# Two layers: gated convolution, latent attention, each followed by product-key experts

A Trainium2 kernel in raw Bass, and a series of changes to it. Each change is traced through the code, then its result is given.

The sync engine streams weight panels into a four-slot ring `raw`; ScalarE copies each panel to `w_hi`, VectorE or GpSimd forms the remainder in `w_lo`, and TensorE sums three products per block into the PSUM banks of `PAN`, which VectorE or ScalarE empties. The conditioning vector is loaded into `crow` on all partitions and ScalarE applies SiLU in place; VectorE's `ada_row` multiplies it with rows in the `ada` slots and accumulates into `ada_sum`, and `modulation` adds the bias and writes `n` columns of `mod`. The eight PSUM banks of 512 fp32 columns are shared over time under the names `PAN`, `STAT`, `SC`, `TR`, `OV`, `YB`, `GB` and `BC`. The engines are ordered by counting semaphores such as `s_silu`, `rms_ready`, `pan_done` and `sq_summed`, and dependent VectorE steps by `drain`.

## The inputs

The reference program's inputs, by name, type and shape:

~~~text
x: float32 [1, 256, 1024]
c: float32 [1, 1024]
positions: int32 [1, 256]
tok_norm: float32 [2, 1024]
ch_norm: float32 [2, 1024]
ada_w: float32 [2, 1024, 6144]
ada_b: float32 [2, 6144]
conv_in_w: float32 [1, 1024, 3072]
conv_w: float32 [1, 3, 1024]
conv_out_w: float32 [1, 1024, 1024]
mla_in_w: float32 [1, 1024, 704]
q_a_norm: float32 [1, 384]
kv_a_norm: float32 [1, 256]
q_b_w: float32 [1, 384, 1536]
kv_b_w: float32 [1, 256, 2048]
q_norm: float32 [1, 192]
k_norm: float32 [1, 192]
mla_out_w: float32 [1, 1024, 1024]
peer_q_w: float32 [2, 1024, 2048]
peer_subkeys: float32 [2, 8, 2, 128, 128]
peer_u: float32 [2, 16384, 1024]
peer_v: float32 [2, 16384, 1024]
~~~

## The kernel

This version passes the check below. Parts that the changes do not touch are left out, as marked.

~~~python
from contextlib import ExitStack
import numpy as np
import concourse.bass as bass
from concourse import mybir
F32 = mybir.dt.float32
F32R = mybir.dt.float32r
BF16 = mybir.dt.bfloat16
F16 = mybir.dt.float16
U32 = mybir.dt.uint32
I32 = mybir.dt.int32
ALU = mybir.AluOpType
ACT = mybir.ActivationFunctionType
AX = mybir.AxisListType
P = 128
D = 1024
KB = D // P
T = 256
TT = T // P
HEADS = 8
Q_LORA, KV_LORA, ROPE, NOPE, VH = 384, 256, 64, 128, 128
HALF_ROPE = ROPE // 2
QB, KVB = Q_LORA // P, KV_LORA // P
KEYS, TOPK = 128, 16
PAIRS = 2 * HEADS
SEL = HEADS * TOPK
EPS = 1e-6
QK_HEAD = NOPE + ROPE
RAW = 4
HI, LO = 4, 2
HI_LEAD = HI - 1
ADA = 4
ADA_FIRST = 40
QUART = KEYS // 4
AHEAD = QUART
GT = 16
DUP = 4
STEPS = ((0, 1), (2,), (3, 4), (5,))
QUAD = 4
CANDS = 64
CAND_ROWS = ((0, 0, 1, 16), (16, 1, 3, 8), (40, 4, 4, 4), (56, 8, 8, 1))
G_SCALE = 2.0 ** 14
NEG = -3.0e38
C_ID, C_ONE, C_MASK = 0, 128, 256
C_HEAD = 640
C_GROUP = C_HEAD + 15
C_FIRST = C_GROUP + 12
C_SPREAD = C_FIRST + 8
C_FREQ = C_SPREAD + 2 * P
C_N = C_FREQ + 1
V_TOK, V_CH, V_ADAB, V_CONV, V_QA, V_KVA, V_QN, V_KN = 0, 16, 32, 128, 152, 155, 157, 160
V_N = 164
STAGES = [("conv_in", 24), ("conv_out", 8), ("sel0", 24), ("ahead0", 24), ("mix0", 192), ("last0", 32),
# ... lines 53 to 63 left out
WIDTHS = {BASE["q_b"] + _j: 2 * Q_LORA for _j in range(6)} | {BASE["k_b"] + _j: 2 * KV_LORA for _j in range(4)}
TWO_PI = 2.0 * np.pi
# ... lines 66 to 68 left out
ROUND = 12582912.0
def program(nc, xT_in, c_in, pos_in, vec_in, con_in, ada_in, pan_in, key_in, iota_in, u_in, v_in, out):
    ctx = ExitStack()
    with ctx:
        def sb(name, shape, dt=F32):
            return ctx.enter_context(nc.sbuf_tensor(name, shape, dt))
        def sem(name):
            return ctx.enter_context(nc.semaphore(name))
# ... lines 77 to 102 left out
        wt_hi = sb("wt_hi", [P, 2, 2 * T], F32R)
        wt_lo = sb("wt_lo", [P, 2, 2 * T], F32R)
        zero = sb("zero", [P, P], F32R)
        warm_to = sb("warm_to", [P, 1])
        act32 = ring_g[:, 0:2048]
        s_sb = ring_g[:, 2048:3200].rearrange("p (e n) -> p e n", e=3)
        pT = ring_g[:, 3200:3968].rearrange("p (e n) -> p e n", e=2)
        cosb = ring_g[:, 3584:3840]
        sinb = ring_g[:, 3840:4096]
        rms = ring_g[:, 4096:4608]
        rstd = ring_g[:, 4608:5120]
        q_sb = ring_g[:, 5120:5632].rearrange("p (e n) -> p e n", e=2)
        ang = ring_g[:, 7296:7552]
        tmp = ring_g[:, 7552:7808]
        posi = ring_g[:, 7808:8064].bitcast(I32)
        ada = arena[:, 10240:10240 + ADA * D].rearrange("p (a d) -> p a d", d=D)
        sq = arena[:, 0:2048]
        c_sb = arena[:, 2048:2048 + T]
        u_pad = arena[:, 2560:2560 + T + 2]
        conv_t = arena[:, 3072:3072 + T]
        sq_sum = arena[:, 3328:3328 + T]
        qn = arena[:, 0:2048]
        qr = arena[:, 2048:3072]
        kn = arena[:, 3072:5120]
        kr = arena[:, 5120:6144]
        vv = arena[:, 6144:8192]
        sqn = arena[:, 8192:10240]
        sqr = arena[:, 10240:11264]
        rotq = arena[:, 8192:9216]
        rot = arena[:, 11264:12288]
        sqk = arena[:, 12288:14336]
        sqkr = arena[:, 14336:14848]
        qz = arena[:, 12288:16384]
        kraw = act32[:, 0:512]
        lat = act32[:, 512:512 + 5 * T]
        smax = sb("smax", [P, 3, 2])
        ssum = sb("ssum", [P, 3, 2])
        topv = arena[:, 0:TT * 2 * TOPK]
        work = arena[:, 3072:3072 + 2 * TT * P]
        cand = arena[:, 512:512 + TT * CANDS]
        cwork = arena[:, 1024:1024 + TT * CANDS]
        dec_f = arena[:, 2048:2048 + SEL * QUAD].bitcast(BF16)
        keyx = arena[:, 12288:12288 + TT * SEL].bitcast(BF16)
        row_f = arena[:, 12544:12544 + TT * SEL]
        col_f = arena[:, 12800:12800 + TT * SEL]
        from_f = arena[:, 13056:13056 + TT * SEL]
        iota_w = arena[:, 5120:5120 + KEYS * GT // 2].bitcast(BF16)
        eq = arena[:, 13312:13312 + SEL * TOPK].bitcast(BF16)
        eab = arena[:, 6144:6144 + TT * 2 * SEL]
        esum = arena[:, 6656:6656 + 16]
        top_i = arena[:, 10240:10752].bitcast(U32).rearrange("p (t n) -> p t n", t=TT)
        best_v = arena[:, 10752:11008].rearrange("p (t n) -> p t n", t=TT)
        best_p = arena[:, 11008:11264].bitcast(U32).rearrange("p (t n) -> p t n", t=TT)
        gate = arena[:, 11264:11520].rearrange("p (t n) -> p t n", t=TT)
        dec_u = arena[:, 11520:12032].bitcast(U32).rearrange("p (x n) -> p x n", x=2)
        keys = arena[:, 8192:8192 + PAIRS * KEYS]
        yrow = arena[:, 0:TT * D]
        ps = [ctx.enter_context(nc.psum_tensor(f"bank{b}", [P, 512], F32)) for b in range(8)]
        PAN = ps[0:2]
        STAT = ps[2]
        SC = ps[3:5]
        TR = ps[5:7]
        OV = ps[7]
        YB = ps[2:6]
        GB = ps[6:8]
        BC = [ps[b] for b in (0, 1, 3, 4, 5, 6)]
        ident = con[:, C_ID:C_ID + P]
        ones = con[:, C_ONE:C_ONE + P]
        s_const = sem("constants_landed")
        s_iota = sem("later_constants_landed")
        s_eps = sem("eps_set")
        s_key = sem("subkeys_landed")
        s_out = sem("output_stored")
        s_pos = sem("positions_landed")
        landed = [sem(f"panel_landed{i}") for i in range(RAW)]
        hi_done = sem("panel_hi_ready")
        lo_done = sem("panel_lo_ready")
        pan_done = sem("panel_multiplied")
        evac = {n: sem(f"evacuated_{n}") for n, _ in STAGES}
        ada_landed = [sem(f"ada_landed{i}") for i in range(ADA)]
        ada_used = sem("ada_rows_used")
        ada1_landed = sem("ada1_landed")
        ada1_used = sem("ada1_used")
        ada_seen = sem("ada_slot_seen_free")
        s_silu = sem("silu_c_ready")
        x_ready = sem("x_ready")
        sq_ready = sem("squares_ready")
        sum_ready = sem("square_sums_ready")
        rms_ready = sem("rms_ready")
        sq_block = sem("block_squares_ready")
        sq_summed = sem("square_blocks_summed")
        scaled = sem("x_scaled")
# ... lines 195 to 248 left out
        def ring(stage, j, unroll=0, it=0):
            i = BASE[stage] + j
            step = unroll // RAW * 16
            return i % RAW, i % LO, it * step + 16 * (i // RAW + 1), it * unroll + (i + 1)
        @block.sync
        def _(sp):
            def load(src, index, stage, j, unroll=0, it=0, width=D):
                slot, _, _, n = ring(stage, j, unroll, it)
                sp.wait_ge(lo_done, n)
                sp.dma_start(raw[:, slot, 0:width], src[bass.ds(index, 1), :, 0:width].rearrange("o p n -> p (o n)")
                             ).then_inc(landed[slot], 16)
            def load_panel(stage, j, unroll=0, it=0, width=D):
                load(pan_in, it * unroll + (DENSE[stage] + j), stage, j, unroll, it, width)
            def load_ada(n, row, slot):
                sp.wait_ge(ada_used, n + 1)
                sp.dma_start(ada[:, slot, :], ada_in[bass.ds(row, 1)].rearrange("o p n -> p (o n)")
                             ).then_inc(ada_landed[slot], 16)
            def load_experts(l):
                k0 = KEYS * l
# ... lines 268 to 284 left out
                with sp.Fori(0, 8) as it:
                    for j in range(4):
                        load(v_in, it * 4 + (k0 + 3 * QUART + j), f"last{l}", j, 4, it)
            sp.dma_start(crow[:], c_in.partition_broadcast(P)).then_inc(s_const, 16)
            sp.dma_start(vec[:], vec_in).then_inc(s_const, 16)
            sp.dma_start(xT[:], xT_in).then_inc(s_const, 16)
            sp.dma_start(con[:, 0:C_MASK], con_in[:, 0:C_MASK]).then_inc(s_const, 16)
            for first in (KB, 0):
# ... lines 293 to 327 left out
            sp.wait_ge(x_ready, 4)
            sp.dma_start(out, xT[:]).then_inc(s_out, 16)
            sp.wait_ge(s_out, 16)
        @block.tensor
        def _(pe):
            def product(bank, slots, col0, kb, act0, halves=None):
                for k in range(kb):
                    if halves and k % (KB // 2) == 0:
                        pe.wait_ge(halves[0], halves[1] + 1 + k // (KB // 2))
                    w = slice(col0 + k * P, col0 + (k + 1) * P)
                    a = slice((act0 + k) * T, (act0 + k + 1) * T)
                    pe.matmul(bank, w_hi[:, slots[0], w], act_hi[:, a], start=(k == 0), stop=False)
                    pe.matmul(bank, w_hi[:, slots[0], w], act_lo[:, a], start=False, stop=False)
                    last = pe.matmul(bank, w_lo[:, slots[1], w], act_hi[:, a], start=False, stop=(k == kb - 1))
                return last
            def wait_panel(stage, j, unroll=0, it=0):
                slots = wait_split(stage, j, unroll, it)
                pe.wait_ge(evac[stage], it * unroll + (j + 1))
                return slots
            def full_panel(stage, j, unroll=0, it=0, halves=None):
                slots = wait_panel(stage, j, unroll, it)
                product(PAN[j % 2][:, 0:T], slots, 0, KB, 0, halves).then_inc(pan_done, 1)
            def square_sums(n):
                for t in range(TT):
                    pe.wait_ge(sq_ready, n - 1 + t + 1)
                    for k in range(KB):
                        mm = pe.matmul(STAT[:, t * P:(t + 1) * P], ones, sq[:, t * D + k * P:t * D + (k + 1) * P],
                                       start=(k == 0), stop=(k == KB - 1))
                mm.then_inc(sum_ready, 1)
            def block_square_sum(n):
                pe.wait_ge(sq_summed, n // 2)
                pe.matmul(STAT[:, 0:T], ones, sq_sum, start=True, stop=True).then_inc(sum_ready, 1)
            def wait_split(stage, j, unroll, it):
                slot, lo_slot, _, n = ring(stage, j, unroll, it)
                pe.wait_ge(lo_done, n + RAW)
                return slot, lo_slot
            def u_panel(l, stage, j, unroll, it, nth, bank, halves=None):
                slots = wait_split(stage, j, unroll, it)
                pe.wait_ge(pan_read[l], nth)
                product(bank[:, 0:T], slots, 0, KB, 0, halves).then_inc(pan_done, 1)
            def v_panel(stage, j, unroll, it, par, e):
                slots = wait_split(stage, j, unroll, it)
                for t in range(TT):
                    a = slice(e * T + t * P, e * T + (t + 1) * P)
                    for wt, parts in ((wt_hi, (0, 1)), (wt_lo, (0,))):
                        for v in parts:
                            for n in range(2):
                                mm = pe.matmul(YB[2 * t + n][:], wt[:, par, a], (w_hi, w_lo)[v][:, slots[v], n * 512:(n + 1) * 512],
                                               start=False, stop=False, skip_group_check=True)
                mm.then_inc(pan_done, 1)
# ... lines 378 to 397 left out
            def peer(l):
                block_square_sum(2 * l + 2)
                pe.wait_ge(s_key, 16 * (l + 1))
                def scores(it, h, p):
                    pe.wait_ge(pan_read[l], it * 12 + (3 * h + p + 3))
                    pe.wait_ge(sc_used, it * 8 + (16 * l + 2 * h + p + 1))
                    for t in range(TT):
                        mm = pe.matmul(SC[p][:, t * P:(t + 1) * P], q_sb[:, p, t * P:(t + 1) * P],
                                       keys[:, bass.ds((it * 8 + (2 * h + p)) * KEYS, KEYS)], start=True, stop=True)
                    mm.then_inc(sc_done, 1)
# ... lines 408 to 449 left out
                for t in range(TT):
                    pe.wait_ge((y0_copied, y1_copied)[t], l + 1)
                    for g in range(2):
# ... lines 453 to 457 left out
                        mm.then_inc(yt_done, 1)
            def latent_sums(bank, n, k0, blocks):
                pe.wait_ge(lat_sq, n)
                for k in range(blocks):
                    mm = pe.matmul(bank[:, 0:T], ones, sqn[:, (k0 + k) * T:(k0 + k + 1) * T],
                                   start=(k == 0), stop=(k == blocks - 1))
                mm.then_inc(lat_sum, 1)
            def head_sums(bank, n, nope, rope):
                pe.wait_ge(head_sq, n)
                for h in range(HEADS):
                    pe.matmul(bank[0:HEADS, 0:T], con[:, C_HEAD + 7 - h:C_HEAD + 15 - h], nope[:, h * T:(h + 1) * T],
                              start=(h == 0), stop=False)
                for i, (src, c) in enumerate(rope):
                    mm = pe.matmul(bank[0:HEADS, 0:T], con[:, c:c + HEADS], src, start=False,
                                   stop=(i == len(rope) - 1))
                mm.then_inc(head_sum, 1)
            def attention():
# ... lines 475 to 481 left out
                for j in range(6):
                    slots = wait_panel("q_b", j)
                    product(PAN[j % 2][:, 0:T], slots, 0, QB, 0)
                    product(PAN[j % 2][:, T:2 * T], slots, Q_LORA, QB, 0).then_inc(pan_done, 1)
                pe.wait_ge(act_ready, 2)
                for j in range(4):
                    slots = wait_panel("k_b", j)
                    product(PAN[j % 2][:, 0:T], slots, 0, KVB, QB)
                    product(PAN[j % 2][:, T:2 * T], slots, KV_LORA, KVB, QB).then_inc(pan_done, 1)
                head_sums(OV, 1, sqn, [(sqr[:, (2 * x + i) * T:(2 * x + i + 1) * T], C_GROUP + 4 - 4 * i)
                                       for x in range(2) for i in range(2)])
# ... lines 493 to 573 left out
        def _(act):
            def split_hi(stage, j, unroll=0, it=0):
                slot, _, count, n = ring(stage, j, unroll, it)
                width = D if unroll else WIDTHS.get(BASE[stage] + j, D)
                act.wait_ge(landed[slot], count)
                act.wait_ge(pan_done, n)
                nc.scalar.copy(w_hi[:, slot, 0:width], raw[:, slot, 0:width]).then_inc(hi_done, 1)
            def split_act(n, c0, width):
                act.wait_ge(f32_ready, n)
                nc.scalar.copy(act_hi[:, c0:c0 + width], lat[:, c0:c0 + width]).then_inc(act_hi_ready, 1)
            def warm(func):
                nc.scalar.activation(warm_to[:], eps[:], func)
            def squares(t):
                by_block = lambda a, w: a.rearrange("p (k t) -> p k t", t=w)
                nc.scalar.activation(by_block(sq[:, t * D:(t + 1) * D], P), by_block(xT[:], T)[:, :, t * P:(t + 1) * P],
                                     ACT.Square).then_inc(sq_ready, 1)
            def rms_of(n):
                act.wait_ge(sum_ready, n)
                nc.scalar.activation(rms[:, 0:T], STAT[:, 0:T], ACT.Sqrt, bias=eps[:], scale=1.0 / D
                                     ).then_inc(rms_ready, 1)
            def normalise(n, l, s0):
                for half in range(2):
                    act.wait_ge(scaled, 2 * n - 1 + half)
                    for k in range(half * KB // 2, (half + 1) * KB // 2):
                        c = l * 48 + s0 * KB + k
                        i = nc.scalar.activation(act_hi[:, k * T:(k + 1) * T], act32[:, k * T:(k + 1) * T],
                                                 ACT.Identity, bias=mod[:, c:c + 1])
                    i.then_inc(norm_hi, 1)
            def residual_panels(stage):
                warm(ACT.Sqrt)
                for i in range(KB):
                    act.wait_ge(evac[stage], i + 3)
                    c = slice(i * T, (i + 1) * T)
                    nc.scalar.activation(sq[:, c], xT[:, c], ACT.Square).then_inc(sq_block, 1)
                    if i + HI_LEAD < KB:
                        split_hi(stage, i + HI_LEAD)
            def gelu(l, stage, j, unroll, it, bank, slot):
                act.wait_ge(pan_done, ring(stage, j, unroll, it)[3] + HI)
                nc.scalar.activation(ring_g[:, bass.ds(slot * T, T)], bank[:, 0:T], ACT.Gelu).then_inc(pan_read[l], 1)
            def copy_gates(quarter, par, count, token0):
                act.wait_ge(g_done, count + 2)
                g = arena[:, quarter % 2 * QUART * T:(quarter % 2 + 1) * QUART * T].rearrange("p (a t) -> p a t", t=T)
                nc.scalar.copy(g[:, :, bass.ds(token0, GT)], GB[par][:].rearrange("p (t a) -> p a t", a=QUART)
                               ).then_inc(g_read, 1)
            def copy_first(quarter, count, token0):
                act.wait_ge(g_done, count + 2)
                g = arena[:, quarter % 2 * QUART * T:(quarter % 2 + 1) * QUART * T].rearrange("p (a t) -> p a t", t=T)
                for n in range(2):
                    i = nc.scalar.copy(g[:, :, bass.ds(token0 + n * (GT // 2), GT // 2)],
                                       GB[n][:].rearrange("p (t x a) -> p x a t", x=2, a=QUART)[:, 0])
                i.then_inc(g_first, 1)
            def split_weighted(par, count):
                act.wait_ge(w_mul, count)
                nc.scalar.copy(wt_hi[:, par, :], w32[:]).then_inc(wt_hi_ready, 1)
            def peer(l):
                rms_of(2 * l + 2)
# ... lines 630 to 635 left out
                with act.Fori(0, 2) as it:
                    for h in range(4):
                        for j in range(3):
                            i = 3 * h + j
                            split_hi(f"sel{l}", i + HI_LEAD, 12, it)
                            if j < 2:
                                act.wait_ge(pan_done, ring(f"sel{l}", i, 12, it)[3] + HI)
                                nc.scalar.copy(q_sb[:, j, :], PAN[i % 2][:, 0:T]).then_inc(pan_read[l], 1)
                            else:
                                gelu(l, f"sel{l}", i, 12, it, PAN[i % 2], it * 4 + h)
                def ahead_u(j, unroll=0, it=0):
                    split_hi(f"ahead{l}", j + HI_LEAD, unroll, it)
                    gelu(l, f"ahead{l}", j, unroll, it, PAN[j % 2], it * 4 + (HEADS + j))
# ... lines 649 to 675 left out
                for q in range(3):
                    with act.Fori(0, 8) as it:
                        for s in range(2):
# ... lines 679 to 682 left out
                            split_hi(f"mix{l}", j + 2 + HI_LEAD, 8, it)
                            gelu(l, f"mix{l}", j + 2, 8, it, PAN[1], it * 4 + (2 * s + 1))
                            copy_first(q + 1, it * 2 + (64 * l + 16 * (q + 1) + s + 1), (it * 2 + s) * GT)
                            split_weighted(1 - s, it * 2 + (64 * l + 16 * q + s + 2))
                            split_hi(f"mix{l}", j + 3 + HI_LEAD, 8, it)
                def last_body(it, end):
                    for s in range(2):
                        if not (end and s and l):
                            split_hi(f"last{l}", 2 * s + HI_LEAD, 4, it)
                        if not (end and s):
                            split_weighted(1 - s, it * 2 + (64 * l + 48 + s + 2))
                        if not (end and l):
                            split_hi(f"last{l}", 2 * s + 1 + HI_LEAD, 4, it)
                with act.Fori(0, 7) as it:
                    last_body(it, False)
                last_body(7, True)
                act.wait_ge(pan_done, ring(f"last{l}", 31)[3] + HI)
                for n in range(2):
                    i = nc.scalar.mul(yrow[:, n * 512:(n + 1) * 512], YB[n][:], 1.0 / G_SCALE)
                i.then_inc(y0_copied, 1)
                if l == 0:
                    warm(ACT.Sqrt)
                    for t in range(TT):
                        act.wait_ge(yt_added, 2 * t + 2)
                        squares(t)
            act.sem_inc(g_read, 2)
            act.wait_ge(s_const, 64)
            nc.scalar.activation(crow[:], crow[:], ACT.Silu).then_inc(s_silu, 1)
            for t in range(TT):
                squares(t)
            act.wait_ge(s_eps, 1)
            warm(ACT.Sqrt)
            rms_of(1)
            for j in range(2):
                split_hi("conv_in", j)
            normalise(1, 0, 0)
            split_hi("conv_in", 2)
            with act.Fori(0, 2) as it:
                for b in range(4):
                    for j in range(3):
                        split_hi("conv_in", 3 * b + j + HI_LEAD, 12, it)
            act.wait_ge(conv_gated, 1)
            for half in range(2):
                c = slice(half * D, (half + 1) * D)
                nc.scalar.copy(act_hi[:, c], act32[:, c]).then_inc(conv_hi, 1)
            residual_panels("conv_out")
            peer(0)
            rms_of(3)
            normalise(3, 1, 0)
            for j in range(7):
# ... lines 733 to 736 left out
                if j == 5:
                    act.wait_ge(lat_sum, 1)
                    nc.scalar.activation(rms[:, 0:T], OV[:, 0:T], ACT.Sqrt, bias=eps[:], scale=1.0 / Q_LORA
                                         ).then_inc(lat_rms, 1)
                    act.wait_ge(lat_in, 2)
# ... lines 742 to 754 left out
            for j in range(4):
                split_hi("k_b", j + HI_LEAD)
                if j == 1:
                    act.wait_ge(evac["q_b"], 6 + 2)
                    nc.scalar.activation(sqn, qn, ACT.Square)
                    nc.scalar.activation(sqr, qr, ACT.Square).then_inc(head_sq, 1)
            split_hi("v_b", HI_LEAD)
            act.wait_ge(evac["k_b"], 4 + 2)
            nc.scalar.activation(sqk, kn, ACT.Square)
            nc.scalar.activation(sqkr, kraw, ACT.Square).then_inc(head_sq, 1)
            for i, bank in enumerate((OV, STAT)):
                act.wait_ge(head_sum, i + 1)
                nc.scalar.activation(rms[0:HEADS, i * T:(i + 1) * T], bank[0:HEADS, 0:T], ACT.Sqrt,
                                     bias=eps[0:HEADS], scale=1.0 / QK_HEAD).then_inc(head_rms, 1)
            warm(ACT.Exp)
            split_hi("v_b", 1 + HI_LEAD)
# ... lines 771 to 777 left out
            for i in range(HEADS + 3):
                if 2 <= i <= HEADS + 1:
                    act.wait_ge(p_tr, i - 1)
                    nc.scalar.copy(pT[:, i % 2, :], TR[i % 2][:, 0:384]).then_inc(p_copied, 1)
                if i < HEADS:
                    act.wait_ge(s_masked, i + 1)
# ... lines 784 to 788 left out
                if i >= 3:
                    h = i - 3
                    act.wait_ge(o_done, h + 1)
                    nc.scalar.copy(act_hi[:, h * T:(h + 1) * T], (OV, STAT)[h % 2][:, 0:T]).then_inc(o_hi, 1)
            residual_panels("mla_out")
            peer(1)
        @block.gpsimd
        def _(pool):
            def split_lo(stage, j, unroll=0, it=0):
                slot, lo_slot, _, n = ring(stage, j, unroll, it)
                width = D if unroll else WIDTHS.get(BASE[stage] + j, D)
                pool.wait_ge(hi_done, n)
                pool.wait_ge(pan_done, n + HI - LO)
                pool.tensor_tensor(w_lo[:, lo_slot, 0:width], raw[:, slot, 0:width],
                                   w_hi[:, slot, 0:width].bitcast(F32), ALU.subtract).then_inc(lo_done, 1)
            def select_panels(l):
                with pool.Fori(0, 6) as it:
                    for j in range(4):
                        split_lo(f"sel{l}", j, 4, it)
                with pool.Fori(0, 6) as it:
                    for j in range(4):
                        split_lo(f"ahead{l}", j, 4, it)
                split_lo(f"mix{l}", 0)
# ... lines 812 to 832 left out
            select_panels(1)
        @block.vector
        def _(dve):
            def split_lo(stage, j, unroll=0, it=0):
                slot, lo_slot, _, n = ring(stage, j, unroll, it)
                width = D if unroll else WIDTHS.get(BASE[stage] + j, D)
                dve.wait_ge(hi_done, n)
                dve.wait_ge(pan_done, n + HI - LO)
                dve.tensor_tensor(w_lo[:, lo_slot, 0:width], raw[:, slot, 0:width], w_hi[:, slot, 0:width].bitcast(F32),
                                  ALU.subtract).then_inc(lo_done, 1)
            def split_act(n, c0, width):
                dve.wait_ge(act_hi_ready, n)
                dve.tensor_tensor(act_lo[:, c0:c0 + width], lat[:, c0:c0 + width],
                                  act_hi[:, c0:c0 + width].bitcast(F32), ALU.subtract).then_inc(act_ready, 1)
            def wait_product(stage, j, unroll=0, it=0):
                dve.wait_ge(pan_done, ring(stage, j, unroll, it)[3] + HI)
            def mod_col(l, s):
                return l * 48 + s * KB
            def modulation(col, n):
                dve.drain()
                dve.tensor_tensor(mod[:, bass.ds(col, n)], ada_sum[:, 0:n], vec[:, bass.ds(col + V_ADAB, n)], ALU.add)
                dve.drain()
            def ada_row(row, step, it, j):
                slot = row % ADA
                dve.wait_ge(ada_landed[slot], it * (step // ADA * 16) + 16 * (row // ADA + 1))
                dve.tensor_tensor_reduce(out=ada[:, slot, :], in0=ada[:, slot, :], in1=crow[:], scale=1.0,
                                         scalar=0.0, op0=ALU.mult, op1=ALU.add, accum_out=ada_sum[:, j:j + 1]
                                         ).then_inc(ada_used, 1)
            def ada1_row(n, j):
                dve.wait_ge(ada1_landed, n * 16 + 16)
                dve.tensor_tensor_reduce(out=ada1[:], in0=ada1[:], in1=crow[:], scale=1.0, scalar=0.0, op0=ALU.mult,
                                         op1=ALU.add, accum_out=ada_sum[:, j:j + 1]).then_inc(ada1_used, 1)
            def inverse_rms(n):
                dve.wait_ge(rms_ready, n)
                dve.reciprocal(rstd[:, 0:T], rms[:, 0:T])
            def scale_x(l, g0, s0, release=True):
                sc = mod_col(l, s0 + 1)
                dve.scalar_tensor_tensor(out=gain[:], in0=mod[:, sc:sc + KB], scalar=1.0, in1=vec[:, g0:g0 + KB],
                                         op0=ALU.add, op1=ALU.mult)
                dve.drain()
                for half in range(2):
                    for k in range(half * KB // 2, (half + 1) * KB // 2):
                        c = slice(k * T, (k + 1) * T)
                        dve.scalar_tensor_tensor(out=act32[:, c], in0=xT[:, c], scalar=gain[:, k:k + 1],
                                                 in1=rstd[:, 0:T], op0=ALU.mult, op1=ALU.mult)
                    dve.drain()
                    if release:
                        dve.sem_inc(scaled, 1)
            def normalised_lo(n, l, s0):
                sh = mod_col(l, s0)
                for half in range(2):
                    dve.wait_ge(norm_hi, 2 * n - 1 + half)
                    for k in range(half * KB // 2, (half + 1) * KB // 2):
                        c = slice(k * T, (k + 1) * T)
                        i = dve.scalar_tensor_tensor(out=act_lo[:, c], in0=act32[:, c], scalar=mod[:, sh + k:sh + k + 1],
                                                     in1=act_hi[:, c].bitcast(F32), op0=ALU.add, op1=ALU.subtract)
                    i.then_inc(norm_ready, 1)
            def add_to_x(stage, l, last_count):
                dve.drain()
                dve.sem_inc(evac[stage], 2)
                dve.memset(sq_sum, 0.0)
                with dve.Fori(0, 2) as it:
                    for j in range(4):
                        if l == 0:
                            ada_row(32 + j, 4, it, j)
                        wait_product(stage, j, 4, it)
                        xk = xT[:, bass.ds((it * 4 + j) * T, T)]
                        dve.scalar_tensor_tensor(out=xk, in0=PAN[j % 2][:, 0:T],
                                                 scalar=mod[:, bass.ds(it * 4 + (j + mod_col(l, 2)), 1)], in1=xk,
                                                 op0=ALU.mult, op1=ALU.add).then_inc(evac[stage], 1)
                        dve.drain()
                        dve.wait_ge(sq_block, it * 4 + (8 * l + j + 1))
                        dve.tensor_tensor(sq_sum, sq_sum, sq[:, bass.ds((it * 4 + j) * T, T)], ALU.add)
                    if l == 0:
                        modulation(it * 4 + 32, 4)
                dve.drain()
                dve.sem_inc(sq_summed, 1)
                dve.sem_inc(x_ready, 1)
            def best_first(sets, release=0):
                for src, vals, _, _ in sets:
                    dve.max(vals[:, 0:8], src)
                dve.drain()
                for src, vals, idx, _ in sets:
                    dve.max_index(idx[:, 0:8], vals[:, 0:8], src)
                for i, (src, vals, _, spare) in enumerate(sets):
                    r = dve.match_replace(spare, vals[:, 0:8], src, NEG)
                    if i % TT == TT - 1 and i < release * TT:
                        r.then_inc(sc_used, 1)
                dve.drain()
            def best_second(sets):
                for _, vals, _, spare in sets:
                    dve.max(vals[:, 8:16], spare)
                dve.drain()
                for _, vals, idx, spare in sets:
                    dve.max_index(idx[:, 8:16], vals[:, 8:16], spare)
                dve.drain()
# ... lines 929 to 932 left out
                def halves(h):
                    return [(SC[p][:, t * P:(t + 1) * P], tops[:, t, p, :],
                             top_i[:, t, (p * HEADS + h) * TOPK:(p * HEADS + h + 1) * TOPK],
                             work[:, (2 * p + t) * P:(2 * p + t + 1) * P]) for p in range(2) for t in tiles]
                def pairs(h):
                    return [(cands[:, t, :], best_v[:, t, h * TOPK:(h + 1) * TOPK],
                             best_p[:, t, h * TOPK:(h + 1) * TOPK], cwork[:, t * CANDS:(t + 1) * CANDS]) for t in tiles]
                def add_halves():
                    for c0, i0, rows, width in CAND_ROWS:
                        dve.tensor_tensor(cands[:, :, c0:c0 + rows * width].rearrange("p t (i j) -> p t i j", j=width),
                                          tops[:, :, 0, i0:i0 + rows].unsqueeze(3).broadcast_to([P, TT, rows, width]),
                                          tops[:, :, 1, 0:width].unsqueeze(2).broadcast_to([P, TT, rows, width]), ALU.add)
                    dve.drain()
# ... lines 946 to 1025 left out
            def second_key_hots(par, count, token0):
                dve.wait_ge(g_done, count)
                dve.tensor_tensor(wide(hot_b[:, par, :]), each(ib_t, KEYS, token0), numbers(0, KEYS), ALU.is_equal)
            def first_key_hots(quarter, par, token0):
                dve.tensor_tensor(wide(hot_a[:, par, :]), each(ia_t, QUART, token0),
                                  numbers(quarter * QUART, QUART), ALU.is_equal)
                dve.drain()
                for x, g in enumerate((gh_t, gl_t)):
                    part = hot_g[:, par, :].rearrange("p (t x a r) -> p t x a r", t=GT, x=2, r=DUP)[:, :, x]
                    i = dve.tensor_tensor(part, wide(hot_a[:, par, :]), each(g, QUART, token0), ALU.mult)
                i.then_inc(hot_ready, 1)
            def add_gates(quarter, nth, token0):
                dve.wait_ge(g_first, nth)
                g = arena[:, quarter % 2 * QUART * T:(quarter % 2 + 1) * QUART * T].rearrange("p (a t) -> p a t", t=T)
                for n in range(2):
                    two = GB[n][:].rearrange("p (t x a) -> p x a t", x=2, a=QUART)
                    to = g[:, :, bass.ds(token0 + n * (GT // 2), GT // 2)]
                    i = dve.tensor_tensor(to, two[:, 1], to, ALU.add)
                i.then_inc(g_read, 1)
            def weigh(slot, key, count):
                dve.drain()
                dve.wait_ge(g_read, count)
                dve.tensor_tensor(w32[:], ring_g[:, bass.ds(slot * T, 2 * T)], arena[:, bass.ds(key * T, 2 * T)],
                                  ALU.mult).then_inc(w_mul, 1)
            def split_weighted(par, count):
                dve.wait_ge(wt_hi_ready, count)
                dve.tensor_tensor(wt_lo[:, par, :], w32[:], wt_hi[:, par, :].bitcast(F32), ALU.subtract
                                  ).then_inc(wt_ready, 1)
# ... lines 1054 to 1116 left out
            def peer(l):
                inverse_rms(2 * l + 2)
                scale_x(l, V_CH + l * KB, 3)
                normalised_lo(2 * l + 2, l, 3)
                select(l)
                experts(l)
# ... lines 1123 to 1150 left out
            def attention():
# ... lines 1152 to 1174 left out
                for j in range(7):
                    wait_product("mla_in", j)
                    dst = lat[:, j * T:(j + 1) * T] if j < 5 else kraw[:, (j - 5) * T:(j - 4) * T]
                    dve.tensor_copy(dst, PAN[j % 2][:, 0:T]).then_inc(evac["mla_in"], 1)
                    if j in (QB - 1, QB + KVB - 1):
                        dve.drain()
# ... lines 1181 to 1188 left out
                for j in range(6):
                    wait_product("q_b", j)
                    dve.tensor_copy(arena[:, j * 2 * T:(j + 1) * 2 * T], PAN[j % 2][:]).then_inc(evac["q_b"], 1)
                dve.drain()
                dve.sem_inc(evac["k_b"], 2)
                for j in range(4):
                    wait_product("k_b", j)
                    dve.tensor_copy(kn[:, j * 2 * T:(j + 1) * 2 * T], PAN[j % 2][:]).then_inc(evac["k_b"], 1)
                dve.wait_ge(head_rms, 1)
                dve.reciprocal(rstd[0:HEADS, 0:T], rms[0:HEADS, 0:T]).then_inc(head_rstd, 1)
# ... lines 1199 to 1234 left out
                for i in range(HEADS + 3):
# ... lines 1236 to 1244 left out
                    if i < HEADS:
                        h = i
                        dve.wait_ge(s_done, h + 1)
                        dve.tensor_tensor(s_sb[:, h % 3, :], SC[h % 2][:, 0:384], con[:, C_MASK:C_MASK + 384], ALU.add)
                        dve.drain()
                        for t, (c0, c1) in enumerate(((0, P), (P, 3 * P))):
                            dve.tensor_reduce(smax[:, h % 3, t:t + 1], s_sb[:, h % 3, c0:c1], AX.X, ALU.max)
                        dve.drain()
                        dve.tensor_scalar(smax[:, h % 3, :], smax[:, h % 3, :], -float(QK_HEAD) ** -0.5, None, ALU.mult
                                          ).then_inc(s_masked, 1)
                    if i >= 3:
                        h = i - 3
                        dve.wait_ge(o_hi, h + 1)
                        c = slice(h * T, (h + 1) * T)
                        dve.tensor_tensor(act_lo[:, c], (OV, STAT)[h % 2][:, 0:T], act_hi[:, c].bitcast(F32),
                                          ALU.subtract).then_inc(o_copied, 1)
                add_to_x("mla_out", 1, 3)
            dve.memset(eps[:], EPS)
            dve.memset(zero[:].bitcast(F32), 0.0)
            dve.memset(u_pad[:, 0:2], 0.0).then_inc(s_eps, 1)
            dve.sem_inc(lo_done, RAW)
            dve.sem_inc(ada_used, ADA)
            dve.sem_inc(ada1_used, 1)
            dve.sem_inc(sc_used, 2)
            dve.wait_ge(s_const, 64)
            dve.wait_ge(s_silu, 1)
            with dve.Fori(0, 2) as it:
                for j in range(4):
                    ada_row(j, 4, it, j)
                modulation(it * 4 + KB, 4)
            inverse_rms(1)
            scale_x(0, V_TOK, 0, release=False)
            with dve.Fori(0, 2) as it:
                for j in range(4):
                    ada_row(KB + j, 4, it, j)
                modulation(it * 4, 4)
            dve.sem_inc(scaled, 2)
            normalised_lo(1, 0, 0)
            dve.sem_inc(evac["conv_in"], 2)
            with dve.Fori(0, 2) as it:
                for b in range(4):
                    ada_row(16 + 2 * b, 8, it, 2 * (b % 2))
                    wait_product("conv_in", 3 * b, 12, it)
                    dve.tensor_copy(c_sb, PAN[3 * b % 2][:, 0:T]).then_inc(evac["conv_in"], 1)
                    ada_row(17 + 2 * b, 8, it, 2 * (b % 2) + 1)
                    if b % 2:
                        modulation(it * 8 + (16 + 4 * (b // 2)), 4)
                    dve.drain()
                    wait_product("conv_in", 3 * b + 1, 12, it)
                    dve.tensor_tensor(u_pad[:, 2:2 + T], PAN[(3 * b + 1) % 2][:, 0:T], c_sb, ALU.mult
                                      ).then_inc(evac["conv_in"], 1)
                    dve.drain()
                    tap = lambda i: vec[:, bass.ds(it * 4 + (V_CONV + i * KB + b), 1)]
                    dve.tensor_scalar(conv_t, u_pad[:, 0:T], tap(0), None, ALU.mult)
                    for i in (1, 2):
                        dve.drain()
                        dve.scalar_tensor_tensor(out=conv_t, in0=u_pad[:, i:i + T], scalar=tap(i), in1=conv_t,
                                                 op0=ALU.mult, op1=ALU.add)
                    dve.drain()
                    wait_product("conv_in", 3 * b + 2, 12, it)
                    k = bass.ds((it * 4 + b) * T, T)
                    dve.tensor_tensor(act32[:, k], PAN[(3 * b + 2) % 2][:, 0:T], conv_t, ALU.mult
                                      ).then_inc(evac["conv_in"], 1)
            dve.drain()
            dve.sem_inc(conv_gated, 1)
# ... lines 1310 to 1318 left out
def shape_constants():
# ... lines 1320 to 1332 left out
    con[:, C_FREQ] = np.tile(freq.astype(np.float32), 4)
    return con
def kernel(x, c, positions, tok_norm, ch_norm, ada_w, ada_b, conv_in_w, conv_w, conv_out_w,
# ... lines 1336 to 1339 left out
    def cols(v):
        return np.ascontiguousarray(v).reshape(-1, P).T
    def panels(w):
        k, n = w.shape[0] // P, w.shape[1] // P
        return w.reshape(k, P, n, P).transpose(2, 1, 0, 3).reshape(n, P, k * P)
    def packed(p, per):
        n, _, w = p.shape
        out = np.zeros((n // per, P, D), p.dtype)
        out[:, :, 0:per * w] = p.reshape(n // per, per, P, w).transpose(0, 2, 1, 3).reshape(n // per, P, per * w)
        return out
# ... lines 1350 to 1357 left out
    rope_in = [np.tile(mla_in_w[0][:, lora + h * HALF_ROPE:lora + (h + 1) * HALF_ROPE], (1, 4)) for h in range(2)]
# ... lines 1359 to 1367 left out
    ropes = lambda v: [np.tile(v[NOPE + h * HALF_ROPE:NOPE + (h + 1) * HALF_ROPE], 4)[:, None] for h in range(2)]
# ... lines 1369 to 1387 left out
    ins = [nc.dram_tensor("in_" + n, a.shape, mybir.dt.from_np(a.dtype), kind="ExternalInput").ap() for n, a in arrays.items()]
    out = nc.dram_tensor("out", (P, KB * T), F32, kind="ExternalOutput").ap()
# ... lines 1390 to 1393 left out
~~~

## The check

Each version is built for the chip and then run in the instruction-level simulator with its race detector on. The run must end, and the outputs must be finite and agree with the reference within bounds. A version can fail by a data race (a PSUM bank conflict among them), a semaphore race, a deadlock, NaN or inf, wrong values, a read of memory that it has not written, or a refusal by the build. The simulator fills memory that was never written with NaN and refuses most reads of bytes that still belong to an earlier tile.

## Change 1, to the kernel above

~~~diff
--- before.py
+++ after.py
@@ -157,7 +157,10 @@
         dec_u = arena[:, 11520:12032].bitcast(U32).rearrange("p (x n) -> p x n", x=2)
         keys = arena[:, 8192:8192 + PAIRS * KEYS]
         yrow = arena[:, 0:TT * D]
-        ps = [ctx.enter_context(nc.psum_tensor(f"bank{b}", [P, 512], F32)) for b in range(8)]
+        banks = lambda b, n: ctx.enter_context(nc.psum_tensor(f"bank{b}", [P, n * 512], F32))
+        ps = [banks(b, 1) for b in range(5)]
+        pair = banks(5, 2)
+        ps += [pair[:, 0:512], pair[:, 512:1024], banks(7, 1)]
         PAN = ps[0:2]
         STAT = ps[2]
         SC = ps[3:5]
@@ -166,6 +169,10 @@
         YB = ps[2:6]
         GB = ps[6:8]
         BC = [ps[b] for b in (0, 1, 3, 4, 5, 6)]
+        silu_c = pair[:]
+        u_pad = ps[7][:, 0:T + 2]
+        conv_sum = ps[7][:, T + 2:T + 6]
+        sq_part = ps[4][:, 0:T]
         ident = con[:, C_ID:C_ID + P]
         ones = con[:, C_ONE:C_ONE + P]
         s_const = sem("constants_landed")
@@ -707,9 +714,10 @@
                         squares(t)
             act.sem_inc(g_read, 2)
             act.wait_ge(s_const, 64)
-            nc.scalar.activation(crow[:], crow[:], ACT.Silu).then_inc(s_silu, 1)
+            nc.scalar.activation(silu_c, crow[:], ACT.Silu).then_inc(s_silu, 1)
             for t in range(TT):
                 squares(t)
+            nc.scalar.copy(crow[:], silu_c)
             act.wait_ge(s_eps, 1)
             warm(ACT.Sqrt)
             rms_of(1)
@@ -848,9 +856,9 @@
                 dve.wait_ge(pan_done, ring(stage, j, unroll, it)[3] + HI)
             def mod_col(l, s):
                 return l * 48 + s * KB
-            def modulation(col, n):
-                dve.drain()
-                dve.tensor_tensor(mod[:, bass.ds(col, n)], ada_sum[:, 0:n], vec[:, bass.ds(col + V_ADAB, n)], ALU.add)
+            def modulation(col, n, sums=ada_sum):
+                dve.drain()
+                dve.tensor_tensor(mod[:, bass.ds(col, n)], sums[:, 0:n], vec[:, bass.ds(col + V_ADAB, n)], ALU.add)
                 dve.drain()
             def ada_row(row, step, it, j):
                 slot = row % ADA
@@ -1277,7 +1285,7 @@
             with dve.Fori(0, 2) as it:
                 for j in range(4):
                     ada_row(KB + j, 4, it, j)
-                modulation(it * 4, 4)
+                modulation(it * 4, 4, conv_sum)
             dve.sem_inc(scaled, 2)
             normalised_lo(1, 0, 0)
             dve.sem_inc(evac["conv_in"], 2)
@@ -1288,7 +1296,7 @@
                     dve.tensor_copy(c_sb, PAN[3 * b % 2][:, 0:T]).then_inc(evac["conv_in"], 1)
                     ada_row(17 + 2 * b, 8, it, 2 * (b % 2) + 1)
                     if b % 2:
-                        modulation(it * 8 + (16 + 4 * (b // 2)), 4)
+                        modulation(it * 8 + (16 + 4 * (b // 2)), 4, conv_sum)
                     dve.drain()
                     wait_product("conv_in", 3 * b + 1, 12, it)
                     dve.tensor_tensor(u_pad[:, 2:2 + T], PAN[(3 * b + 1) % 2][:, 0:T], c_sb, ALU.mult
~~~

The change moves the SiLU output, `u_pad` and a new `conv_sum` into PSUM, copies `silu_c` back to `crow` after the squares, and passes `conv_sum` to two `modulation` calls. Two things are to be checked: whether `conv_sum` holds the sums of `ada_row` when `modulation` reads it, and whether the copy into `crow` is ordered before every read of `crow` by `ada_row`.

`ada_row` is unchanged and ends in `accum_out=ada_sum[:, j:j + 1]`, while `modulation(it * 4, 4, conv_sum)` reads columns 258 to 261 of bank 7. The sums are not in the buffer that is read, which is a fault. It is met later: that call stands behind `inverse_rms(1)`, whose `rms_ready` ScalarE raises in `rms_of(1)`, further down its program than the copy.

`nc.scalar.copy(crow[:], silu_c)` reads the 1024 columns that `nc.scalar.activation(silu_c, crow[:], ACT.Silu)` writes in banks 5 and 6. The Silu raises `s_silu` to 1, but ScalarE's last wait ahead of the copy is `act.wait_ge(s_const, 64)`, which counts four DMAs. Only the two `squares` calls stand between, and they wait for nothing.

Issue order does not give completion, so the copy's read of `silu_c` races with the Silu's write. `dve.wait_ge(s_silu, 1)` passes on the Silu too, so the first loop's reads of `crow` are not ordered after the copy either; that conflict also needs the copy, whose operand is read first.

Verdict: it fails with a data race.

Result: the version failed with a data race.

~~~text
RaceCondition: Single-core race (core 0)
READ(bank5) without proper synchronization with prior op WRITE(bank5) which is Activation instruction #1, but this READ is only synchronized with Activation instructions through #0.
Prior Instruction I-6788 : ACT Activation wait:S[constants_landed]>=64 out=[dt.float32@bank5_set:[[1024, 128], [1, 1024]]] in=[dt.float32@crow_set:[[1024, 128], [1, 1024]], 0, 1, 0] func=ActivationFunctionType.Silu  update:S[silu_c_ready]++1
Current Instruction I-6791 : ACT TensorCopy out=[dt.float32@crow_set:[[1024, 128], [1, 1024]]] in=[dt.float32@bank5_set:[[1024, 128], [1, 1024]]] 
~~~

## Change 2, to the kernel above

~~~diff
--- before.py
+++ after.py
@@ -118,7 +118,6 @@
         ada = arena[:, 10240:10240 + ADA * D].rearrange("p (a d) -> p a d", d=D)
         sq = arena[:, 0:2048]
         c_sb = arena[:, 2048:2048 + T]
-        u_pad = arena[:, 2560:2560 + T + 2]
         conv_t = arena[:, 3072:3072 + T]
         sq_sum = arena[:, 3328:3328 + T]
         qn = arena[:, 0:2048]
@@ -157,7 +156,10 @@
         dec_u = arena[:, 11520:12032].bitcast(U32).rearrange("p (x n) -> p x n", x=2)
         keys = arena[:, 8192:8192 + PAIRS * KEYS]
         yrow = arena[:, 0:TT * D]
-        ps = [ctx.enter_context(nc.psum_tensor(f"bank{b}", [P, 512], F32)) for b in range(8)]
+        banks = lambda b, n: ctx.enter_context(nc.psum_tensor(f"bank{b}", [P, n * 512], F32))
+        ps = [banks(b, 1) for b in range(5)]
+        pair = banks(5, 2)
+        ps += [pair[:, 0:512], pair[:, 512:1024], banks(7, 1)]
         PAN = ps[0:2]
         STAT = ps[2]
         SC = ps[3:5]
@@ -166,6 +168,10 @@
         YB = ps[2:6]
         GB = ps[6:8]
         BC = [ps[b] for b in (0, 1, 3, 4, 5, 6)]
+        silu_c = pair[:]
+        u_pad = ps[7][:, 0:T + 2]
+        conv_sum = ps[7][:, T + 2:T + 6]
+        sq_part = ps[4][:, 0:T]
         ident = con[:, C_ID:C_ID + P]
         ones = con[:, C_ONE:C_ONE + P]
         s_const = sem("constants_landed")
@@ -708,6 +714,8 @@
             act.sem_inc(g_read, 2)
             act.wait_ge(s_const, 64)
             nc.scalar.activation(crow[:], crow[:], ACT.Silu).then_inc(s_silu, 1)
+            act.wait_ge(s_silu, 1)
+            nc.scalar.copy(silu_c, crow[:]).then_inc(s_silu, 1)
             for t in range(TT):
                 squares(t)
             act.wait_ge(s_eps, 1)
@@ -848,15 +856,15 @@
                 dve.wait_ge(pan_done, ring(stage, j, unroll, it)[3] + HI)
             def mod_col(l, s):
                 return l * 48 + s * KB
-            def modulation(col, n):
-                dve.drain()
-                dve.tensor_tensor(mod[:, bass.ds(col, n)], ada_sum[:, 0:n], vec[:, bass.ds(col + V_ADAB, n)], ALU.add)
-                dve.drain()
-            def ada_row(row, step, it, j):
+            def modulation(col, n, sums=ada_sum):
+                dve.drain()
+                dve.tensor_tensor(mod[:, bass.ds(col, n)], sums[:, 0:n], vec[:, bass.ds(col + V_ADAB, n)], ALU.add)
+                dve.drain()
+            def ada_row(row, step, it, j, by=silu_c):
                 slot = row % ADA
                 dve.wait_ge(ada_landed[slot], it * (step // ADA * 16) + 16 * (row // ADA + 1))
-                dve.tensor_tensor_reduce(out=ada[:, slot, :], in0=ada[:, slot, :], in1=crow[:], scale=1.0,
-                                         scalar=0.0, op0=ALU.mult, op1=ALU.add, accum_out=ada_sum[:, j:j + 1]
+                dve.tensor_tensor_reduce(out=ada[:, slot, :], in0=ada[:, slot, :], in1=by, scale=1.0,
+                                         scalar=0.0, op0=ALU.mult, op1=ALU.add, accum_out=conv_sum[:, j:j + 1]
                                          ).then_inc(ada_used, 1)
             def ada1_row(n, j):
                 dve.wait_ge(ada1_landed, n * 16 + 16)
@@ -890,21 +898,22 @@
             def add_to_x(stage, l, last_count):
                 dve.drain()
                 dve.sem_inc(evac[stage], 2)
-                dve.memset(sq_sum, 0.0)
-                with dve.Fori(0, 2) as it:
-                    for j in range(4):
-                        if l == 0:
-                            ada_row(32 + j, 4, it, j)
-                        wait_product(stage, j, 4, it)
-                        xk = xT[:, bass.ds((it * 4 + j) * T, T)]
-                        dve.scalar_tensor_tensor(out=xk, in0=PAN[j % 2][:, 0:T],
-                                                 scalar=mod[:, bass.ds(it * 4 + (j + mod_col(l, 2)), 1)], in1=xk,
-                                                 op0=ALU.mult, op1=ALU.add).then_inc(evac[stage], 1)
-                        dve.drain()
-                        dve.wait_ge(sq_block, it * 4 + (8 * l + j + 1))
-                        dve.tensor_tensor(sq_sum, sq_sum, sq[:, bass.ds((it * 4 + j) * T, T)], ALU.add)
+                for j in range(KB):
                     if l == 0:
-                        modulation(it * 4 + 32, 4)
+                        ada_row(32 + j, 0, 0, j % 4)
+                    wait_product(stage, j)
+                    xk = xT[:, j * T:(j + 1) * T]
+                    dve.scalar_tensor_tensor(out=xk, in0=PAN[j % 2][:, 0:T], scalar=mod[:, mod_col(l, 2) + j:mod_col(l, 2) + j + 1],
+                                             in1=xk, op0=ALU.mult, op1=ALU.add).then_inc(evac[stage], 1)
+                    dve.drain()
+                    dve.wait_ge(sq_block, 8 * l + j + 1)
+                    sqk = sq[:, j * T:(j + 1) * T]
+                    if j == 0:
+                        dve.tensor_copy(sq_part, sqk)
+                    else:
+                        dve.tensor_tensor(sq_part if j < KB - 1 else sq_sum, sq_part, sqk, ALU.add)
+                    if l == 0 and j % 4 == 3:
+                        modulation(29 + j, 4, conv_sum)
                 dve.drain()
                 dve.sem_inc(sq_summed, 1)
                 dve.sem_inc(x_ready, 1)
@@ -1270,14 +1279,15 @@
             dve.wait_ge(s_silu, 1)
             with dve.Fori(0, 2) as it:
                 for j in range(4):
-                    ada_row(j, 4, it, j)
-                modulation(it * 4 + KB, 4)
+                    ada_row(j, 4, it, j, crow[:])
+                modulation(it * 4 + KB, 4, conv_sum)
             inverse_rms(1)
             scale_x(0, V_TOK, 0, release=False)
+            dve.wait_ge(s_silu, 2)
             with dve.Fori(0, 2) as it:
                 for j in range(4):
                     ada_row(KB + j, 4, it, j)
-                modulation(it * 4, 4)
+                modulation(it * 4, 4, conv_sum)
             dve.sem_inc(scaled, 2)
             normalised_lo(1, 0, 0)
             dve.sem_inc(evac["conv_in"], 2)
@@ -1288,7 +1298,7 @@
                     dve.tensor_copy(c_sb, PAN[3 * b % 2][:, 0:T]).then_inc(evac["conv_in"], 1)
                     ada_row(17 + 2 * b, 8, it, 2 * (b % 2) + 1)
                     if b % 2:
-                        modulation(it * 8 + (16 + 4 * (b // 2)), 4)
+                        modulation(it * 8 + (16 + 4 * (b // 2)), 4, conv_sum)
                     dve.drain()
                     wait_product("conv_in", 3 * b + 1, 12, it)
                     dve.tensor_tensor(u_pad[:, 2:2 + T], PAN[(3 * b + 1) % 2][:, 0:T], c_sb, ALU.mult
~~~

The change places a copy of the SiLU vector, `u_pad`, the `ada_row` sums and the running square sum in PSUM, and unrolls the loop of `add_to_x`. Two things are to be checked: whether `silu_c` stays intact in its two banks until the last `ada_row` reads it, and whether every `modulation` call reads the buffer that its row sums were written to.

`silu_c` is 1024 fp32 columns, 4096 bytes: banks 5 and 6. ScalarE fills it once, behind `act.wait_ge(s_silu, 1)`, and raises `s_silu` to 2. The first loop passes `crow[:]`, and `dve.wait_ge(s_silu, 2)` precedes the first `ada_row` that uses the default. The convolution's products lie in `PAN` and the square sums in `STAT`, banks 0 to 2. The last `ada_row`, row 39, is in `add_to_x`, where a `drain` and `dve.sem_inc(sq_summed, 1)` follow it. TensorE's `peer(0)` opens with `block_square_sum(2)`, which waits for that count, and ScalarE's opens with `rms_of(2)`, which waits for its `sum_ready`. Their use of the pair therefore comes after the last read.

`ada_row` now accumulates into `conv_sum`, columns 0 to 3. Both opening loops, the `conv_in` loop at odd `b`, and `add_to_x` at `j` of 3 and 7 call `modulation` with `conv_sum`, each after four rows have filled it. `modulation` drains before it reads, so each of these calls sees its own sums.

Verdict: it passes the check.

Result: the version passed the check.

## Change 3, on top of change 2

~~~diff
--- before.py
+++ after.py
@@ -1283,7 +1283,6 @@
                 modulation(it * 4 + KB, 4, conv_sum)
             inverse_rms(1)
             scale_x(0, V_TOK, 0, release=False)
-            dve.wait_ge(s_silu, 2)
             with dve.Fori(0, 2) as it:
                 for j in range(4):
                     ada_row(KB + j, 4, it, j)
~~~

The change removes `dve.wait_ge(s_silu, 2)` ahead of the second loop of `ada_row` calls, the first that reads `silu_c`. Two things are to be checked: whether the wait on `rms_ready` in `inverse_rms(1)` orders these reads after `nc.scalar.copy(silu_c, crow[:])`, and whether the earlier loop's reads of `crow` are fully covered by `dve.wait_ge(s_silu, 1)`.

ScalarE's program has, in order, `nc.scalar.copy(silu_c, crow[:])`, two `squares`, `warm(ACT.Sqrt)` and the Sqrt of `rms_of(1)`, which raises `rms_ready` to 1. The copy is four instructions ahead of that Sqrt. The PSUM page of the Trainium skill states that ScalarE's queue is a strict FIFO and that an increment attached to an engine instruction fires on its completion. `inverse_rms(1)` holds VectorE at `dve.wait_ge(rms_ready, n)` with `n` of 1, and the second loop stands behind it and behind `scale_x`. Its first read of `silu_c` therefore follows the copy, and ScalarE's write to banks 5 and 6 is over.

In the first loop `ada_row` is passed `crow[:]`. `crow` is filled by a DMA counted in `s_const` and rewritten by the Silu, whose completion raises `s_silu` to 1. The copy's increment comes only behind `act.wait_ge(s_silu, 1)`, so a count of 1 always stands for the Silu. The copy itself only reads `crow`. `dve.wait_ge(s_silu, 1)` thus covers the first loop's reads.

Verdict: it passes the check.

Result: the version passed the check.

## Change 4, on top of change 2

~~~diff
--- before.py
+++ after.py
@@ -1287,7 +1287,7 @@
             with dve.Fori(0, 2) as it:
                 for j in range(4):
                     ada_row(KB + j, 4, it, j)
-                modulation(it * 4, 4, conv_sum)
+                modulation(it * 4, 4)
             dve.sem_inc(scaled, 2)
             normalised_lo(1, 0, 0)
             dve.sem_inc(evac["conv_in"], 2)
~~~

The change drops the `conv_sum` argument from the `modulation(it * 4, 4)` call, so that this call takes its default, `ada_sum`. Two things are to be checked: whether `ada_sum` holds the four sums of the preceding `ada_row` calls when `modulation` reads it, and whether the `mod` columns written here hold the right shifts when `scaled` releases `normalise`.

In the version it starts from, `ada_row` ends in `accum_out=conv_sum[:, j:j + 1]`, so the four calls `ada_row(KB + j, 4, it, j)` leave their sums in bank 7, columns 258 to 261. The call now takes `sums=ada_sum` and reads `ada_sum[:, 0:4]` in SBUF.

VectorE's program up to this call is printed whole: three `memset` calls on `eps`, `zero` and `u_pad`, the semaphore increments, the first loop, `inverse_rms(1)` and `scale_x`. The first loop also accumulates into `conv_sum`. `ada1_row`, the function that still writes `ada_sum`, has not been called. So on the first trip, at `it` of 0, `modulation` reads four columns of `ada_sum` that hold no sums and were never written.

The `mod` columns written here are 0 to 7, the shifts that `normalise(1, 0, 0)` takes as `bias=mod[:, c:c + 1]`. `dve.sem_inc(scaled, 2)` comes after the closing `drain`, so the order is right, but the values are bias plus unwritten memory. A chip would add whatever bytes lie there into the shifts.

Verdict: it reads memory that it has not written, or goes out of bounds.

Result: the version read memory that it had not written, or went out of bounds.

~~~text
RuntimeError: Attempt to read data for sbuf tensor ada_sum (id: 12) accessed memory that's uninitialized
~~~

## Change 5, on top of change 2

~~~diff
--- before.py
+++ after.py
@@ -1279,7 +1279,7 @@
             dve.wait_ge(s_silu, 1)
             with dve.Fori(0, 2) as it:
                 for j in range(4):
-                    ada_row(j, 4, it, j, crow[:])
+                    ada_row(j, 4, it, j)
                 modulation(it * 4 + KB, 4, conv_sum)
             inverse_rms(1)
             scale_x(0, V_TOK, 0, release=False)
~~~

The change drops the `crow[:]` argument from the first loop's `ada_row` calls, so that they multiply by the default, `silu_c`. Two things are to be checked: whether `dve.wait_ge(s_silu, 1)` orders these reads of `silu_c` after `nc.scalar.copy(silu_c, crow[:])` has completed, and whether no ScalarE write to the banks of `pair` coincides with these VectorE reads.

ScalarE raises `s_silu` twice. The Silu into `crow` makes it 1; `nc.scalar.copy(silu_c, crow[:])` stands behind `act.wait_ge(s_silu, 1)` and makes it 2 on completion. VectorE's wait ahead of the first loop is `dve.wait_ge(s_silu, 1)`, so the count that releases the copy also releases these reads. `dve.wait_ge(s_silu, 2)` comes only after this loop. Inside `ada_row` the wait is on `ada_landed[slot]`, 16 for row 0, which counts the DMA of the row. No wait on VectorE ahead of the first of these reads covers the copy.

`silu_c` is banks 5 and 6 on all 128 partitions. The copy writes all of it, and `ada_row(0, 4, it, 0)` reads all of it as `in1=by`, beginning in bank 5. The PSUM page of the Trainium skill states that a ScalarE write and a VectorE read on one bank and quadrant are not arbitrated: they raise `PSUM_COLLISION`, and the colliding read returns wrong data. Nothing keeps these two apart, so the first `ada_row` is an unordered access to bank 5, on a chip as well.

Verdict: it fails with a data race.

Result: the version failed with a data race.

~~~text
PsumBankConflict: PSUM bank conflict (core 0): DVE READ(bank5) and the earlier Activation WRITE(bank5) both use PSUM bank 5, partitions 0-31, and nothing orders them: the earlier instruction is Activation instruction #2 and engine DVE is only synchronized with Activation instructions through #1. Two engines may not access one 2048-byte PSUM bank within the same 32-partition quadrant at the same time, reads included and whether or not their bytes overlap (here partitions 0-127 on Activation and 0-127 on DVE): the bank is one single-ported RAM per partition and the hardware does not arbitrate. On trn2 the NEFF runs to completion and NRT reports TRAINIUM_NC_ERROR_TYPE_PSUM_COLLISION (NRT_EXEC_COMPLETED_WITH_ERR, code 1004), a colliding read can return corrupted data and a colliding Activation or DVE write is mostly dropped; measured for every pairing of a PE write, an Activation read or write and a DVE read or write in one block, clean across quadrants and across banks. Order the two with a semaphore wait, or put them on different banks. (neuron-cc's scheduler fences such pairs, in a pass concourse does not run; Tile serializes the accesses to each PSUM bank.)
[cut]
~~~
